# A change to a kernel

A Trainium2 kernel in Tile. Each change is traced through the code before it is run; then its result is given, and at the end why.

## The inputs

From the reference program:

~~~python
D_MODEL = 1024
BATCH = 1
SEQ = 512
DEPTH = 1
D_MIX = D_MODEL
D_HGRN = D_MIX // 2
N_HGRN_HEADS = 4
HGRN_HEAD_DIM = D_HGRN // N_HGRN_HEADS
D_CONV = D_MIX - D_HGRN
N_CONV_GROUPS = 8
CONV_WIDTH = 31
D_FF = 2816
CHUNK = 64
ALPHA = (2.0 * DEPTH) ** 0.25
BETA = (8.0 * DEPTH) ** -0.25
LN_EPS = 1e-5
RMS_EPS = 1e-6
D_IN = 4 * D_HGRN + 2 * D_CONV
kernel_name = 'hgrn2_conformer_conv_hybrid_deepnorm'
_first_inputs = setup_inputs
_narrow_inputs = setup_inputs
~~~

The reference program's inputs, by name, type and shape:

~~~text
x: float32 [1, 512, 1024]
ffn1_w_gate: float32 [1, 1024, 2816]
ffn1_w_up: float32 [1, 1024, 2816]
ffn1_w_down: float32 [1, 2816, 1024]
ln1_g: float32 [1, 1024]
ln1_b: float32 [1, 1024]
w_in: float32 [1, 1024, 3072]
lb_logits: float32 [2, 512]
hgrn_norm_g: float32 [1, 512]
conv_w: float32 [1, 31, 1, 512]
conv_b: float32 [1, 512]
conv_ln_g: float32 [1, 512]
conv_ln_b: float32 [1, 512]
w_out: float32 [1, 1024, 1024]
ln2_g: float32 [1, 1024]
ln2_b: float32 [1, 1024]
ffn2_w_gate: float32 [1, 1024, 2816]
ffn2_w_up: float32 [1, 1024, 2816]
ffn2_w_down: float32 [1, 2816, 1024]
ln3_g: float32 [1, 1024]
ln3_b: float32 [1, 1024]
~~~

## The kernel

This version passes the check below.

~~~python
from collections import deque
import concourse.bass as bass
import concourse.tile as tile
from concourse import mybir
from concourse._compat import with_exitstack
from concourse.masks import make_identity
F32 = mybir.dt.float32
F32R = mybir.dt.float32r
U8 = mybir.dt.uint8
AF = mybir.ActivationFunctionType
ALU = mybir.AluOpType
PSUM = bass.MemoryType.PSUM
P = 128
T = 512
D = 1024
FF = 2816
NT = T // P
NK = D // P
NF = FF // P
NH = 4
NC = 4
CW = 31
ALPHA = 2.0 ** 0.25
LN_EPS = 1e-5
RMS_EPS = 1e-6
MASKED = (1, 2, 4, 8)
COPIED = (16, 32, 64)
V_LB, V_CB, V_CG, V_CBB, V_CW = 0, 8, 12, 16, 20
V_N = V_CW + NC * CW
AHEAD = 4
@with_exitstack
def decoder_layer(ctx, tc, x_tok, x_t, vec, bcast, ng, w_gu1, w_d1, w_i, w_g, w_col, w_o, w_gu2, w_d2, out):
    nc = tc.nc
    const = ctx.enter_context(tc.tile_pool(name="const", bufs=1))
    act = ctx.enter_context(tc.tile_pool(name="act", bufs=1))
    parts = ctx.enter_context(tc.tile_pool(name="parts", bufs=6))
    raws = ctx.enter_context(tc.tile_pool(name="raws", bufs=2))
    small = ctx.enter_context(tc.tile_pool(name="small", bufs=4))
    banks = ctx.enter_context(tc.tile_pool(name="banks", bufs=1, space=PSUM))
    def bank(i, *shape):
        return banks.tile([P, *(shape or (512,))], F32, tag=f"bank{i}", name=f"bank{i}")
    def fetch(src, shape, pieces, lo_engine):
        raw = raws.tile([P, 1024], F32, tag="raw", name="raw")
        hi = parts.tile([P, 1024], F32R, tag="whi", name="whi")
        lo = parts.tile([P, 1024], F32R, tag="wlo", name="wlo")
        n = 1024 // pieces
        for s in (slice(i * n, (i + 1) * n) for i in range(pieces)):
            nc.sync.dma_start(out=raw[:, s], in_=src[:, s])
        for s in (slice(i * n, (i + 1) * n) for i in range(pieces)):
            nc.scalar.copy(hi[:, s], raw[:, s])
            lo_engine.tensor_tensor(lo[:, s], raw[:, s], hi[:, s].bitcast(F32), op=ALU.subtract)
        a, b = shape
        return hi.rearrange("p (a b) -> p a b", a=a), lo.rearrange("p (a b) -> p a b", a=a)
    todo, ready = deque(), deque()
    def ahead(n):
        while todo and len(ready) < n:
            ready.append(fetch(*todo.popleft()))
    def plan(srcs, shape, lo_engine, pieces=1):
        todo.extend((s, shape, pieces, lo_engine) for s in srcs)
    def unit():
        ahead(1 + AHEAD)
        return ready.popleft()
    tok, ch = (2, 512), (NK, P)
    plan([w_gu1[f, s] for f in range(2) for s in range(2)], ch, nc.vector, 4)
    plan([w_gu1[f, s] for f in range(2, NF) for s in range(2)], ch, nc.vector)
    plan([w_d1[h, u] for h in range(2) for u in range(NF // 2)], tok, nc.vector)
    plan([w_col[n] for n in (8, 9, 10, 11)], ch, nc.vector)
    plan([w_col[n] for n in (0, 4, 1, 5, 12, 13)], ch, nc.gpsimd)
    plan([w_i[u] for u in range(4)], tok, nc.gpsimd)
    plan([w_col[n] for n in (14, 15, 2, 6, 3, 7)], ch, nc.gpsimd)
    plan([w_g[u] for u in range(4)], tok, nc.gpsimd)
    plan([w_o[h, u] for h in range(2) for u in (2, 3, 0, 1)], tok, nc.gpsimd)
    plan([w_gu2[f, s] for f in range(NF) for s in range(2)], ch, nc.vector)
    plan([w_d2[h, u] for h in range(2) for u in range(NF // 2)], tok, nc.vector)
    def mm3(ps, lh, ll, rh, rl, first, last):
        nc.tensor.matmul(ps, lhsT=lh, rhs=rh, start=first, stop=False)
        nc.tensor.matmul(ps, lhsT=lh, rhs=rl, start=False, stop=False)
        nc.tensor.matmul(ps, lhsT=ll, rhs=rh, start=False, stop=last)
    xh = act.tile([P, NK, T], F32R, name="xh")
    xl = act.tile([P, NK, T], F32R, name="xl")
    xres = [act.tile([P, D], F32, name=f"xres{i}") for i in range(NT)]
    ident = const.tile([P, P], F32, name="ident")
    negh = const.tile([P, 1], F32, name="negh")
    vecs = const.tile([P, V_N], F32, name="vecs")
    lb = const.tile([P, NH], F32, name="lb")
    oml = const.tile([P, NH], F32, name="oml")
    masks = const.tile([P, len(MASKED) + 1, P], U8, name="masks")
    gain = const.tile([P, D], F32, name="gain")
    bias = const.tile([P, D], F32, name="bias")
    def load_gb(i):
        nc.sync.dma_start(out=gain, in_=bcast[2 * i:2 * i + 1, :].broadcast_to([P, D]))
        nc.sync.dma_start(out=bias, in_=bcast[2 * i + 1:2 * i + 2, :].broadcast_to([P, D]))
    def rstd_of(var, eps, n):
        r = small.tile([P, n], F32, tag=f"rstd{n}", name="rstd")
        nc.gpsimd.tensor_scalar(r, var, eps, None, op0=ALU.add)
        nc.gpsimd.tensor_tensor(r, r, negh.broadcast_to([P, n]) if n > 1 else negh, op=ALU.pow)
        return r
    def transposed(i, b):
        for half in range(2):
            ps = bank(b + half, 4, P)
            for j in range(4):
                k = 4 * half + j
                nc.tensor.transpose(ps[:, j, :], xres[i][:, k * P:(k + 1) * P], ident)
            h = xh[:, 4 * half:4 * half + 4, i * P:(i + 1) * P]
            l = xl[:, 4 * half:4 * half + 4, i * P:(i + 1) * P]
            nc.scalar.copy(h, ps)
            nc.vector.tensor_tensor(l, ps, h.bitcast(F32), op=ALU.subtract)
    def scaled(i):
        nc.gpsimd.tensor_scalar(xres[i], xres[i], ALPHA, 1.0, op0=ALU.mult, op1=ALU.mult)
    def rows_out(ks, per, lhs, accs, factor, late, finish):
        n_units = len(ks) // per
        stats = [small.tile([P, 2, 6], F32, tag="stats", name="stats") for _ in range(NT)]
        for half in range(2):
            acc = [bank(b) for b in accs[half]]
            n_late = late if half else 0
            def part(u, hi, lo, i):
                for j in range(per):
                    n = per * u + j
                    h, l = lhs(ks[n])
                    mm3(acc[i], h[:, i * P:(i + 1) * P], l[:, i * P:(i + 1) * P],
                        hi[:, j, :], lo[:, j, :], n == 0, n == len(ks) - 1)
            for u in range(n_units - n_late):
                hi, lo = unit()
                for i in range(NT):
                    part(u, hi, lo, i)
            if n_late:
                ahead(n_late)
                kept = [(u, *unit_now()) for u in range(n_units - n_late, n_units)]
                ahead(6 - n_late)
            for i in range(NT):
                if n_late:
                    for u, hi, lo in kept:
                        part(u, hi, lo, i)
                    if i == NT - 1:
                        ahead(6)
                z = xres[i][:, half * 512:(half + 1) * 512]
                nc.vector.scalar_tensor_tensor(z, acc[i], factor, z, op0=ALU.mult, op1=ALU.add)
                nc.vector.bn_stats(stats[i][:, half, :], z)
                if half == 1:
                    mv = small.tile([P, 2], F32, tag="mv", name="mv")
                    nc.vector.bn_aggr(mv, stats[i])
                    r = rstd_of(mv[:, 1:2], LN_EPS, 1)
                    for c in range(2):
                        s = slice(c * 512, (c + 1) * 512)
                        nc.vector.scalar_tensor_tensor(xres[i][:, s], xres[i][:, s], mv[:, 0:1], gain[:, s],
                                                       op0=ALU.subtract, op1=ALU.mult)
                    for c in range(2):
                        s = slice(c * 512, (c + 1) * 512)
                        nc.vector.scalar_tensor_tensor(xres[i][:, s], xres[i][:, s], r, bias[:, s],
                                                       op0=ALU.mult, op1=ALU.add)
                    finish(i)
    def unit_now():
        return ready.popleft()
    def columns(ps, hi, lo, sl=slice(0, T)):
        for k in range(NK):
            mm3(ps[:, sl], hi[:, k, :], lo[:, k, :], xh[:, k, sl], xl[:, k, sl], k == 0, k == NK - 1)
    def four_halved(pp):
        ahead(4)
        us = [unit_now() for _ in range(4)]
        for t in range(2):
            for ps, (hi, lo) in zip(pp, us):
                columns(ps, hi, lo, slice(256 * t, 256 * (t + 1)))
        ahead(AHEAD)
    def ffn(finish, interleaved, halved, late):
        with tc.tile_pool(name="ffn", bufs=1) as fp, tc.tile_pool(name="ffn2", bufs=2) as fp2:
            hh = fp.tile([P, NF, T], F32R, name="hh")
            hl = fp.tile([P, NF, T], F32R, name="hl")
            def evacuate(f, pg, pu):
                s = fp2.tile([P, T], F32, tag="s", name="s")
                nc.scalar.activation(s, pg, AF.Silu)
                nc.vector.tensor_tensor(s, pu, s, op=ALU.mult)
                nc.scalar.copy(hh[:, f, :], s)
                nc.vector.tensor_tensor(hl[:, f, :], s, hh[:, f, :].bitcast(F32), op=ALU.subtract)
            start = 0
            if interleaved:
                us = [unit() for _ in range(4)]
                pp = [bank(i) for i in range(4)]
                for k in range(NK):
                    for ps, (hi, lo) in zip(pp, us):
                        mm3(ps, hi[:, k, :], lo[:, k, :], xh[:, k, :], xl[:, k, :], k == 0, k == NK - 1)
                evacuate(0, *pp[:2])
                evacuate(1, *pp[2:])
                start = 2
            elif halved:
                pp = [bank(i) for i in range(4)]
                four_halved(pp)
                evacuate(0, *pp[:2])
                evacuate(1, *pp[2:])
                start = 2
            for f in range(start, NF):
                pp = []
                for s in range(2):
                    hi, lo = unit()
                    ps = bank(2 * (f % 2) + s)
                    columns(ps, hi, lo)
                    pp.append(ps)
                evacuate(f, *pp)
            rows_out(range(NF), 2, lambda k: (hh[:, k, :], hl[:, k, :]),
                     ((4, 5, 6, 7), (0, 1, 2, 3)), 0.5, late, finish)
    with tc.tile_pool(name="first", bufs=4) as fst:
        for k in range(NK):
            r = fst.tile([P, T], F32, tag="xr", name="xr")
            nc.scalar.dma_start(out=r, in_=x_t[:, k, :])
            nc.scalar.copy(xh[:, k, :], r)
            nc.vector.tensor_tensor(xl[:, k, :], r, xh[:, k, :].bitcast(F32), op=ALU.subtract)
            if k == 0:
                ahead(2)
            elif k == 1:
                ahead(4)
        make_identity(nc, ident)
        nc.gpsimd.memset(negh, -0.5)
        nc.gpsimd.dma_start(out=vecs, in_=vec)
        for i in range(NT):
            nc.gpsimd.dma_start(out=xres[i], in_=x_tok[i])
            scaled(i)
        l0, l1 = vecs[:, V_LB:V_LB + NH], vecs[:, V_LB + NH:V_LB + 2 * NH]
        mx = fst.tile([P, NH], F32, name="mx")
        e = fst.tile([P, 2, NH], F32, name="e")
        nc.vector.tensor_tensor(mx, l0, l1, op=ALU.max)
        nc.vector.tensor_tensor(e[:, 0, :], l0, mx, op=ALU.subtract)
        nc.vector.tensor_tensor(e[:, 1, :], l1, mx, op=ALU.subtract)
        nc.scalar.activation(e, e, AF.Exp)
        nc.vector.tensor_tensor(mx, e[:, 0, :], e[:, 1, :], op=ALU.add)
        nc.vector.reciprocal(mx, mx)
        nc.vector.tensor_tensor(lb, e[:, 0, :], mx, op=ALU.mult)
        nc.vector.tensor_scalar(oml, lb, -1.0, 1.0, op0=ALU.mult, op1=ALU.add)
        ones = fst.tile([P, P], F32, name="ones")
        nc.gpsimd.memset(ones, 1.0)
        mf = fst.tile([P, P], F32, name="mf")
        for n, m in enumerate(MASKED):
            nb = P // (2 * m)
            pat = mf.rearrange("p (b h m) -> p b h m", b=nb, h=2)
            nc.gpsimd.affine_select(out=pat, in_=ones.rearrange("p (b h m) -> p b h m", b=nb, h=2),
                                    pattern=[[-2 * m, nb], [0, 2], [0, m]], compare_op=ALU.is_ge,
                                    fill=0.0, base=0, channel_multiplier=1)
            nc.gpsimd.affine_select(out=pat, in_=pat,
                                    pattern=[[2 * m, nb], [0, 2], [0, m]], compare_op=ALU.is_ge,
                                    fill=0.0, base=m - 1, channel_multiplier=-1)
            nc.gpsimd.affine_select(out=pat, in_=pat,
                                    pattern=[[0, nb], [1, 2], [0, m]], compare_op=ALU.is_gt,
                                    fill=0.0, base=0, channel_multiplier=0)
            nc.gpsimd.tensor_copy(masks[:, n, :], mf)
        nc.gpsimd.tensor_copy(masks[:, len(MASKED), :], ident)
    load_gb(0)
    def after(i):
        transposed(i, 4)
        scaled(i)
    ffn(after, True, False, 4)
    with tc.tile_pool(name="mix", bufs=1) as mp, tc.tile_pool(name="mix2", bufs=2) as mp2:
        load_gb(1)
        fq = mp.tile([P, NH, T], F32, name="fq")
        qk = [mp.tile([P, 2, 2, T], F32, name=f"qk{i}") for i in range(2)]
        v = mp.tile([P, NT, 512], F32, name="v")
        gs = mp.tile([P, NT, 512], F32, name="gs")
        c = mp.tile([P, NC, T], F32, name="c")
        ngb = mp.tile([P, 512], F32, name="ngb")
        diag = [mp.tile([P, NT, P], F32, name=f"diag{i}") for i in range(2)]
        off = [mp.tile([P, 768], F32, name=f"off{i}") for i in range(2)]
        ot = mp.tile([P, NT, NH, P], F32, name="ot")
        ss = mp.tile([P, NT, NH], F32, name="ss")
        nc.gpsimd.dma_start(out=ngb, in_=ng.broadcast_to([P, 512]))
        for d in diag:
            nc.gpsimd.memset(d, 0.0)
        at = {(0, 1): 0, (0, 2): 1, (0, 3): 2, (1, 2): 3, (1, 3): 4, (2, 3): 5}
        turn = [0]
        def next_bank():
            turn[0] ^= 1
            return bank(6 + turn[0])
        def rows(evac):
            us = [unit_ahead() for _ in range(4)]
            for i in range(NT):
                ps = next_bank()
                for u, (hi, lo) in enumerate(us):
                    for j in range(2):
                        k = 2 * u + j
                        mm3(ps, xh[:, k, i * P:(i + 1) * P], xl[:, k, i * P:(i + 1) * P],
                            hi[:, j, :], lo[:, j, :], k == 0, k == NK - 1)
                evac(i, ps)
        def unit_ahead():
            ahead(1)
            return ready.popleft()
        def cols():
            hi, lo = unit()
            ps = next_bank()
            columns(ps, hi, lo)
            return ps
        def value(i, ps):
            nc.scalar.copy(v[:, i, :], ps)
        def gate(i, ps):
            nc.scalar.activation(gs[:, i, :], ps, AF.Sigmoid)
            nc.gpsimd.tensor_tensor(gs[:, i, :], gs[:, i, :], ngb, op=ALU.mult)
        def forget_query(h):
            ps = cols()
            s = mp2.tile([P, T], F32, tag="t", name="sg")
            nc.scalar.activation(s, ps, AF.Sigmoid)
            nc.vector.tensor_scalar(fq[:, h, :], s, oml[:, h:h + 1], lb[:, h:h + 1], op0=ALU.mult, op1=ALU.add)
            nc.vector.tensor_scalar(qk[h // 2][:, 1, h % 2, :], fq[:, h, :], -1.0, 1.0, op0=ALU.mult, op1=ALU.add)
            ps = cols()
            nc.scalar.copy(qk[h // 2][:, 0, h % 2, :], ps)
        def gated(n, pg, pv):
            s = mp2.tile([P, T], F32, tag="t", name="sg")
            nc.scalar.activation(s, pg, AF.Sigmoid)
            u = mp.tile([P, T + CW - 1], F32, tag=f"u{n}", name="u")
            nc.gpsimd.memset(u[:, 0:CW - 1], 0.0)
            nc.vector.tensor_tensor(u[:, CW - 1:], pv, s, op=ALU.mult)
            return u
        def convolve(ns, us):
            accs = {n: bank(2 + n % 2) for n in ns}
            for n in ns:
                nc.vector.tensor_scalar(accs[n], us[n][:, 0:T], vecs[:, V_CW + n * CW:V_CW + n * CW + 1],
                                        vecs[:, V_CB + n:V_CB + n + 1], op0=ALU.mult, op1=ALU.add)
            for j in range(1, CW):
                for n in ns:
                    w = V_CW + n * CW + j
                    nc.vector.scalar_tensor_tensor(accs[n], us[n][:, j:j + T], vecs[:, w:w + 1], accs[n],
                                                   op0=ALU.mult, op1=ALU.add)
            for n in ns:
                nc.scalar.copy(c[:, n, :], accs[n])
        nbank = {0: (4, 0), 1: (5, 1)}
        def scores(hp):
            x = qk[hp]
            xf = x.rearrange("p a h t -> p (a h t)")
            q, k = x[:, 0], x[:, 1]
            def score(n, h):
                ps = bank(nbank[h][n % 2], NT, P)
                for g in range(NT):
                    sl = slice(g * P, (g + 1) * P)
                    nc.tensor.matmul(ps[:, g, :], lhsT=k[:, h, sl], rhs=q[:, h, sl], start=True, stop=True)
                return ps
            n = 0
            for h in range(2):
                ps = score(n, h)
                nc.vector.copy_predicated(diag[h], masks[:, len(MASKED):, :].broadcast_to([P, NT, P]), ps)
            f = fq[:, 2 * hp:2 * hp + 2, :]
            nc.vector.tensor_tensor(q, q, f, op=ALU.mult)
            tot = f.rearrange("p h t -> p (h t)")
            for n, m in enumerate(MASKED + COPIED + (128, 256)):
                for h in range(2):
                    if m <= 64:
                        ps = score(n + 1, h)
                        if m in MASKED:
                            nc.vector.copy_predicated(diag[h], masks[:, n:n + 1, :].broadcast_to([P, NT, P]), ps)
                        else:
                            for b in range(0, P, 2 * m):
                                nc.scalar.copy(diag[h][b:b + m, :, b + m:b + 2 * m], ps[b:b + m, :, b + m:b + 2 * m])
                    elif m == 128:
                        ps = bank(nbank[h][(n + 1) % 2], NT, P)
                        for g in (0, 2):
                            nc.tensor.matmul(ps[:, g, :], lhsT=k[:, h, g * P:(g + 1) * P],
                                             rhs=q[:, h, (g + 1) * P:(g + 2) * P], start=True, stop=True)
                        nc.scalar.copy(off[h][:, 0:P], ps[:, 0, :])
                        nc.scalar.copy(off[h][:, 5 * P:6 * P], ps[:, 2, :])
                    else:
                        ps = bank(nbank[h][(n + 1) % 2], 2, 256)
                        for g in (0, 1):
                            nc.tensor.matmul(ps[:, g, :], lhsT=k[:, h, g * P:(g + 1) * P],
                                             rhs=q[:, h, 256:512], start=True, stop=True)
                        nc.scalar.copy(off[h][:, P:5 * P], ps.rearrange("p a b -> p (a b)"))
                if m < 256:
                    nb = 2 * T // (2 * m)
                    part = list(xf.ap[0])
                    ov = bass.AP(tensor=xf.tensor, offset=xf.offset + m, ap=[part, [2 * T - m, 2], [2 * m, nb], [1, m]])
                    tv = bass.AP(tensor=tot.tensor, offset=tot.offset,
                                 ap=[list(tot.ap[0]), [1, 2], [2, nb], [0, m]])
                    nc.vector.tensor_tensor(ov, ov, tv, op=ALU.mult)
                    if m < 128:
                        tt = tot.rearrange("p (b two) -> p b two", two=2)
                        t2 = mp2.tile([P, 512], F32, tag="tot", name="tot")[:, 0:nb]
                        nc.vector.tensor_tensor(t2, tt[:, :, 0], tt[:, :, 1], op=ALU.mult)
                        tot = t2
        def values(hp):
            for h in range(2):
                ps = bank(nbank[h][0], NT, P)
                for i in range(NT):
                    for j in range(i + 1):
                        s = diag[h][:, i, :] if i == j else off[h][:, at[j, i] * P:(at[j, i] + 1) * P]
                        nc.tensor.matmul(ps[:, i, :], lhsT=s, rhs=v[:, j, (2 * hp + h) * P:(2 * hp + h + 1) * P],
                                         start=(j == 0), stop=(j == i))
                nc.scalar.copy(ot[:, :, 2 * hp + h, :], ps)
                for i in range(NT):
                    sq = mp2.tile([P, P], F32, tag="sq", name="sq")
                    nc.scalar.activation(sq, ps[:, i, :], AF.Square, accum_out=ss[:, i, 2 * hp + h:2 * hp + h + 1])
        def norm_gate(hp, b):
            hs = slice(2 * hp, 2 * hp + 2)
            ms = small.tile([P, NT, 2], F32, tag="ms", name="ms")
            nc.vector.tensor_scalar(ms, ss[:, :, hs], 1.0 / P, None, op0=ALU.mult)
            r = rstd_of(ms.rearrange("p a b -> p (a b)"), RMS_EPS, 2 * NT)
            for h in range(2):
                n = 2 * hp + h
                for i in range(NT):
                    nc.vector.scalar_tensor_tensor(ot[:, i, n, :], ot[:, i, n, :], r[:, 2 * i + h:2 * i + h + 1],
                                                   gs[:, i, n * P:(n + 1) * P], op0=ALU.mult, op1=ALU.mult)
                ps = bank(b[h], NT, P)
                for i in range(NT):
                    nc.tensor.transpose(ps[:, i, :], ot[:, i, n, :], ident)
                flat = ps.rearrange("p a b -> p (a b)")
                nc.scalar.copy(ah[:, n, :], flat)
                nc.vector.tensor_tensor(al[n], flat, ah[:, n, :].bitcast(F32), op=ALU.subtract)
        def conv_norm():
            for i in range(NT):
                ps = bank(2, 4, P)
                for n in range(NC):
                    nc.tensor.transpose(ps[:, n, :], c[:, n, i * P:(i + 1) * P], ident)
                stt = small.tile([P, 6], F32, tag="cst", name="cst")
                nc.vector.bn_stats(stt, ps.rearrange("p a b -> p (a b)"))
                mv = small.tile([P, 2], F32, tag="mv", name="mv")
                nc.vector.bn_aggr(mv, stt)
                r = rstd_of(mv[:, 1:2], LN_EPS, 1)
                cn = mp2.tile([P, 4, P], F32, tag="t", name="cn")
                nc.vector.tensor_scalar(cn, ps, mv[:, 0:1], r, op0=ALU.subtract, op1=ALU.mult)
                p2 = bank(3, 4, P)
                for n in range(NC):
                    nc.tensor.transpose(p2[:, n, :], cn[:, n, :], ident)
                nc.scalar.copy(c[:, :, i * P:(i + 1) * P], p2)
            for n in range(NC):
                nc.scalar.activation(c[:, n, :], c[:, n, :], AF.Silu, bias=vecs[:, V_CBB + n:V_CBB + n + 1],
                                     scale=vecs[:, V_CG + n:V_CG + n + 1])
                nc.scalar.copy(bh[:, n, :], c[:, n, :])
                nc.vector.tensor_tensor(bl[:, n, :], c[:, n, :], bh[:, n, :].bitcast(F32), op=ALU.subtract)
        first = [bank(i) for i in (6, 7, 0, 1)]
        four_halved(first)
        us = [gated(0, *first[:2]), gated(1, *first[2:])]
        forget_query(0)
        forget_query(1)
        scores(0)
        convolve((0, 1), us)
        us.append(gated(2, cols(), cols()))
        rows(value)
        values(0)
        us.append(gated(3, cols(), cols()))
        forget_query(2)
        forget_query(3)
        scores(1)
        convolve((2, 3), us)
        ah = mp.tile([P, NH, T], F32R, tag="qk0", name="ah")
        al = [mp.tile([P, T + CW - 1], F32R, tag=f"u{h}", name=f"al{h}")[:, 0:T] for h in range(NH)]
        bh = mp.tile([P, NC, T], F32R, tag="fq", name="bh")
        bl = mp.tile([P, NC, T], F32R, tag="qk1", name="bl")
        conv_norm()
        rows(gate)
        norm_gate(0, (2, 3))
        values(1)
        norm_gate(1, (4, 5))
        def after_mix(i):
            transposed(i, 6)
            scaled(i)
        rows_out((4, 5, 6, 7, 0, 1, 2, 3), 2,
                 lambda k: (ah[:, k, :], al[k]) if k < NH else (bh[:, k - NH, :], bl[:, k - NH, :]),
                 ((2, 3, 6, 7), (0, 1, 4, 5)), 1.0, 4, after_mix)
    load_gb(2)
    def store(i):
        for c in range(2):
            s = slice(c * 512, (c + 1) * 512)
            nc.sync.dma_start(out=out[i * P:(i + 1) * P, s], in_=xres[i][:, s])
    ffn(store, False, True, 4)
def kernel(**inputs):
    import numpy as np
    import concourse.bacc as bacc
    from concourse.bass_utils import run_bass_kernel_spmd
    a = {n: np.asarray(v) for n, v in inputs.items()}
    def gate_up(g, u):
        w = np.stack([g[0], u[0]]).reshape(2, NK, P, NF, P)
        return w.transpose(3, 0, 2, 1, 4).reshape(NF, 2, P, NK * P)
    def down(w, n):
        return w.reshape(n, 2, P, 2, 512).transpose(3, 0, 2, 1, 4).reshape(2, n, P, 1024)
    def rows(w):
        return w.reshape(4, 2, P, 512).transpose(0, 2, 1, 3).reshape(4, P, 1024)
    x = a["x"][0]
    w_in = a["w_in"][0]
    wq, wf, wi, wg, wv, wc = (w_in[:, 512 * i:512 * (i + 1)] for i in range(6))
    both = np.stack([wc.reshape(D, NC, P), wv.reshape(D, NC, P)], 2).reshape(D, D)
    col = np.concatenate([wf, wq, both], 1).reshape(NK, P, 16, P).transpose(2, 1, 0, 3).reshape(16, P, NK * P)
    per = lambda v: v.reshape(-1, P).T
    vec = np.concatenate(
        [per(a["lb_logits"].reshape(-1)), per(a["conv_b"]), per(a["conv_ln_g"]), per(a["conv_ln_b"]),
         a["conv_w"].reshape(CW, NC, P).transpose(2, 1, 0).reshape(P, NC * CW)], 1)
    arrays = {
        "x_tok": x.reshape(NT, P, D),
        "x_t": x.reshape(T, NK, P).transpose(2, 1, 0),
        "vec": vec,
        "bcast": np.concatenate([a[n] for n in ("ln1_g", "ln1_b", "ln2_g", "ln2_b", "ln3_g", "ln3_b")], 0),
        "ng": a["hgrn_norm_g"].reshape(1, 512),
        "w_gu1": gate_up(a["ffn1_w_gate"], a["ffn1_w_up"]),
        "w_d1": down(a["ffn1_w_down"][0], NF // 2),
        "w_i": rows(wi),
        "w_g": rows(wg),
        "w_col": col,
        "w_o": down(a["w_out"][0], NC),
        "w_gu2": gate_up(a["ffn2_w_gate"], a["ffn2_w_up"]),
        "w_d2": down(a["ffn2_w_down"][0], NF // 2),
    }
    arrays = {n: np.ascontiguousarray(v) for n, v in arrays.items()}
    nc = bacc.Bacc("TRN2", target_bir_lowering=False, num_devices=1)
    args = [nc.dram_tensor(n, v.shape, mybir.dt.from_np(v.dtype), kind="ExternalInput").ap() for n, v in arrays.items()]
    res = nc.dram_tensor("out", (T, D), F32, kind="ExternalOutput").ap()
    with tile.TileContext(nc) as tc:
        decoder_layer(tc, *args, res)
    r = run_bass_kernel_spmd(nc, [arrays], core_ids=[0])
    return r.results[0]["out"].reshape(1, T, D)
~~~

## The check

Each version is built for the chip and then run in the instruction-level simulator with its race detector on. The run must end, and the outputs must be finite and agree with the reference within bounds. A version can fail by a data race, a semaphore race, a deadlock, NaN or inf, wrong values, a read of memory that it has not written, or a refusal by the build. The simulator fills memory that was never written with NaN and refuses most reads of bytes that still belong to an earlier tile. Tile gives a tile its slot at its first write; tiles of one tag take their slots in the order in which the code first writes them, while other ready work may be reordered; a deadlock over slots is found when the kernel is built.

## Change 1, to the kernel above

~~~diff
--- before.py
+++ after.py
@@ -1,4 +1,5 @@
 from collections import deque
+from itertools import chain
 import concourse.bass as bass
 import concourse.tile as tile
 from concourse import mybir
@@ -28,6 +29,8 @@
 V_LB, V_CB, V_CG, V_CBB, V_CW = 0, 8, 12, 16, 20
 V_N = V_CW + NC * CW
 AHEAD = 4
+PE = mybir.EngineType.PE
+MM3, IDLE, IDLE_NORM = 0.65, 1.9, 2.0
 @with_exitstack
 def decoder_layer(ctx, tc, x_tok, x_t, vec, bcast, ng, w_gu1, w_d1, w_i, w_g, w_col, w_o, w_gu2, w_d2, out):
     nc = tc.nc
@@ -267,7 +270,8 @@
             turn[0] ^= 1
             return bank(6 + turn[0])
         def rows(evac):
-            us = [unit_ahead() for _ in range(4)]
+            ahead(4)
+            us = [unit_now() for _ in range(4)]
             for i in range(NT):
                 ps = next_bank()
                 for u, (hi, lo) in enumerate(us):
@@ -275,36 +279,59 @@
                         k = 2 * u + j
                         mm3(ps, xh[:, k, i * P:(i + 1) * P], xl[:, k, i * P:(i + 1) * P],
                             hi[:, j, :], lo[:, j, :], k == 0, k == NK - 1)
+                        yield MM3
+                if i == NT - 1:
+                    ahead(AHEAD)
                 evac(i, ps)
-        def unit_ahead():
-            ahead(1)
-            return ready.popleft()
-        def cols():
+        def cols(evac):
             hi, lo = unit()
             ps = next_bank()
-            columns(ps, hi, lo)
-            return ps
+            for k in range(NK):
+                mm3(ps, hi[:, k, :], lo[:, k, :], xh[:, k, :], xl[:, k, :], k == 0, k == NK - 1)
+                yield MM3
+            evac(ps)
+        def run(steps):
+            for _ in steps:
+                pass
+        def weave(main, fill):
+            owed = 0.0
+            for idle in main:
+                owed += idle
+                while owed > 0.0:
+                    t = next(fill, None)
+                    if t is None:
+                        owed = 0.0
+                        break
+                    owed -= t
         def value(i, ps):
             nc.scalar.copy(v[:, i, :], ps)
         def gate(i, ps):
             nc.scalar.activation(gs[:, i, :], ps, AF.Sigmoid)
             nc.gpsimd.tensor_tensor(gs[:, i, :], gs[:, i, :], ngb, op=ALU.mult)
         def forget_query(h):
-            ps = cols()
-            s = mp2.tile([P, T], F32, tag="t", name="sg")
-            nc.scalar.activation(s, ps, AF.Sigmoid)
-            nc.vector.tensor_scalar(fq[:, h, :], s, oml[:, h:h + 1], lb[:, h:h + 1], op0=ALU.mult, op1=ALU.add)
-            nc.vector.tensor_scalar(qk[h // 2][:, 1, h % 2, :], fq[:, h, :], -1.0, 1.0, op0=ALU.mult, op1=ALU.add)
-            ps = cols()
-            nc.scalar.copy(qk[h // 2][:, 0, h % 2, :], ps)
-        def gated(n, pg, pv):
+            def forget(ps):
+                s = mp2.tile([P, T], F32, tag="t", name="sg")
+                nc.scalar.activation(s, ps, AF.Sigmoid)
+                f = fq[:, h, :]
+                nc.vector.tensor_scalar(f, s, oml[:, h:h + 1], lb[:, h:h + 1], op0=ALU.mult, op1=ALU.add)
+                nc.vector.tensor_scalar(qk[h // 2][:, 1, h % 2, :], f, -1.0, 1.0, op0=ALU.mult, op1=ALU.add)
+            def query(ps):
+                nc.scalar.copy(qk[h // 2][:, 0, h % 2, :], ps)
+            return chain(cols(forget), cols(query))
+        us = {}
+        def gate_of(n, pg):
             s = mp2.tile([P, T], F32, tag="t", name="sg")
             nc.scalar.activation(s, pg, AF.Sigmoid)
-            u = mp.tile([P, T + CW - 1], F32, tag=f"u{n}", name="u")
-            nc.gpsimd.memset(u[:, 0:CW - 1], 0.0)
-            nc.vector.tensor_tensor(u[:, CW - 1:], pv, s, op=ALU.mult)
-            return u
-        def convolve(ns, us):
+            us[n] = mp.tile([P, T + CW - 1], F32, tag=f"u{n}", name="u")
+            nc.gpsimd.memset(us[n][:, 0:CW - 1], 0.0)
+            return s
+        def value_of(n, s, pv):
+            nc.vector.tensor_tensor(us[n][:, CW - 1:], pv, s, op=ALU.mult)
+        def gated(n):
+            got = []
+            yield from cols(lambda ps: got.append(gate_of(n, ps)))
+            yield from cols(lambda ps: value_of(n, got[0], ps))
+        def convolve(ns):
             accs = {n: bank(2 + n % 2) for n in ns}
             for n in ns:
                 nc.vector.tensor_scalar(accs[n], us[n][:, 0:T], vecs[:, V_CW + n * CW:V_CW + n * CW + 1],
@@ -327,47 +354,51 @@
                     sl = slice(g * P, (g + 1) * P)
                     nc.tensor.matmul(ps[:, g, :], lhsT=k[:, h, sl], rhs=q[:, h, sl], start=True, stop=True)
                 return ps
-            n = 0
-            for h in range(2):
-                ps = score(n, h)
-                nc.vector.copy_predicated(diag[h], masks[:, len(MASKED):, :].broadcast_to([P, NT, P]), ps)
+            both = [score(0, h) for h in range(2)]
             f = fq[:, 2 * hp:2 * hp + 2, :]
             nc.vector.tensor_tensor(q, q, f, op=ALU.mult)
+            for h in range(2):
+                nc.vector.copy_predicated(diag[h], masks[:, len(MASKED):, :].broadcast_to([P, NT, P]), both[h])
+            yield IDLE
             tot = f.rearrange("p h t -> p (h t)")
             for n, m in enumerate(MASKED + COPIED + (128, 256)):
-                for h in range(2):
-                    if m <= 64:
-                        ps = score(n + 1, h)
-                        if m in MASKED:
-                            nc.vector.copy_predicated(diag[h], masks[:, n:n + 1, :].broadcast_to([P, NT, P]), ps)
-                        else:
-                            for b in range(0, P, 2 * m):
-                                nc.scalar.copy(diag[h][b:b + m, :, b + m:b + 2 * m], ps[b:b + m, :, b + m:b + 2 * m])
-                    elif m == 128:
-                        ps = bank(nbank[h][(n + 1) % 2], NT, P)
+                if m <= 64:
+                    both = [score(n + 1, h) for h in range(2)]
+                else:
+                    both = [bank(nbank[h][(n + 1) % 2], NT, P) for h in range(2)]
+                for h, ps in enumerate(both):
+                    if m == 128:
                         for g in (0, 2):
                             nc.tensor.matmul(ps[:, g, :], lhsT=k[:, h, g * P:(g + 1) * P],
                                              rhs=q[:, h, (g + 1) * P:(g + 2) * P], start=True, stop=True)
+                    elif m == 256:
+                        for g in (0, 1):
+                            nc.tensor.matmul(ps[:, 2 * g:2 * g + 2, :], lhsT=k[:, h, g * P:(g + 1) * P],
+                                             rhs=q[:, h, 256:512], start=True, stop=True)
+                if m < 256:
+                    nb = 2 * T // (2 * m)
+                    ov = bass.AP(tensor=xf.tensor, offset=xf.offset + m,
+                                 ap=[list(xf.ap[0]), [2 * T - m, 2], [2 * m, nb], [1, m]])
+                    tv = bass.AP(tensor=tot.tensor, offset=tot.offset,
+                                 ap=[list(tot.ap[0]), [1, 2], [2, nb], [0, m]])
+                    nc.vector.tensor_tensor(ov, ov, tv, op=ALU.mult)
+                if m < 128:
+                    tt = tot.rearrange("p (b two) -> p b two", two=2)
+                    t2 = mp2.tile([P, 512], F32, tag="tot", name="tot")[:, 0:nb]
+                    nc.vector.tensor_tensor(t2, tt[:, :, 0], tt[:, :, 1], op=ALU.mult)
+                    tot = t2
+                for h, ps in enumerate(both):
+                    if m in MASKED:
+                        nc.vector.copy_predicated(diag[h], masks[:, n:n + 1, :].broadcast_to([P, NT, P]), ps)
+                    elif m <= 64:
+                        for b in range(0, P, 2 * m):
+                            nc.scalar.copy(diag[h][b:b + m, :, b + m:b + 2 * m], ps[b:b + m, :, b + m:b + 2 * m])
+                    elif m == 128:
                         nc.scalar.copy(off[h][:, 0:P], ps[:, 0, :])
                         nc.scalar.copy(off[h][:, 5 * P:6 * P], ps[:, 2, :])
                     else:
-                        ps = bank(nbank[h][(n + 1) % 2], 2, 256)
-                        for g in (0, 1):
-                            nc.tensor.matmul(ps[:, g, :], lhsT=k[:, h, g * P:(g + 1) * P],
-                                             rhs=q[:, h, 256:512], start=True, stop=True)
                         nc.scalar.copy(off[h][:, P:5 * P], ps.rearrange("p a b -> p (a b)"))
-                if m < 256:
-                    nb = 2 * T // (2 * m)
-                    part = list(xf.ap[0])
-                    ov = bass.AP(tensor=xf.tensor, offset=xf.offset + m, ap=[part, [2 * T - m, 2], [2 * m, nb], [1, m]])
-                    tv = bass.AP(tensor=tot.tensor, offset=tot.offset,
-                                 ap=[list(tot.ap[0]), [1, 2], [2, nb], [0, m]])
-                    nc.vector.tensor_tensor(ov, ov, tv, op=ALU.mult)
-                    if m < 128:
-                        tt = tot.rearrange("p (b two) -> p b two", two=2)
-                        t2 = mp2.tile([P, 512], F32, tag="tot", name="tot")[:, 0:nb]
-                        nc.vector.tensor_tensor(t2, tt[:, :, 0], tt[:, :, 1], op=ALU.mult)
-                        tot = t2
+                yield IDLE
         def values(hp):
             for h in range(2):
                 ps = bank(nbank[h][0], NT, P)
@@ -401,6 +432,7 @@
                 ps = bank(2, 4, P)
                 for n in range(NC):
                     nc.tensor.transpose(ps[:, n, :], c[:, n, i * P:(i + 1) * P], ident)
+                yield IDLE_NORM
                 stt = small.tile([P, 6], F32, tag="cst", name="cst")
                 nc.vector.bn_stats(stt, ps.rearrange("p a b -> p (a b)"))
                 mv = small.tile([P, 2], F32, tag="mv", name="mv")
@@ -419,28 +451,30 @@
                 nc.vector.tensor_tensor(bl[:, n, :], c[:, n, :], bh[:, n, :].bitcast(F32), op=ALU.subtract)
         first = [bank(i) for i in (6, 7, 0, 1)]
         four_halved(first)
-        us = [gated(0, *first[:2]), gated(1, *first[2:])]
-        forget_query(0)
-        forget_query(1)
-        scores(0)
-        convolve((0, 1), us)
-        us.append(gated(2, cols(), cols()))
-        rows(value)
-        values(0)
-        us.append(gated(3, cols(), cols()))
-        forget_query(2)
-        forget_query(3)
-        scores(1)
-        convolve((2, 3), us)
-        ah = mp.tile([P, NH, T], F32R, tag="qk0", name="ah")
-        al = [mp.tile([P, T + CW - 1], F32R, tag=f"u{h}", name=f"al{h}")[:, 0:T] for h in range(NH)]
-        bh = mp.tile([P, NC, T], F32R, tag="fq", name="bh")
-        bl = mp.tile([P, NC, T], F32R, tag="qk1", name="bl")
-        conv_norm()
-        rows(gate)
-        norm_gate(0, (2, 3))
-        values(1)
-        norm_gate(1, (4, 5))
+        for n in (0, 1):
+            value_of(n, gate_of(n, first[2 * n]), first[2 * n + 1])
+        run(forget_query(0))
+        run(forget_query(1))
+        with tc.manual_schedule(engines={PE}):
+            fill = chain(gated(2), gated(3), rows(value))
+            weave(scores(0), fill)
+            run(fill)
+            values(0)
+            run(forget_query(2))
+            run(forget_query(3))
+            fill = rows(gate)
+            weave(scores(1), fill)
+            convolve((0, 1))
+            convolve((2, 3))
+            values(1)
+            ah = mp.tile([P, NH, T], F32R, tag="qk0", name="ah")
+            al = [mp.tile([P, T + CW - 1], F32R, tag=f"u{h}", name=f"al{h}")[:, 0:T] for h in range(NH)]
+            bh = mp.tile([P, NC, T], F32R, tag="fq", name="bh")
+            bl = mp.tile([P, NC, T], F32R, tag="qk1", name="bl")
+            weave(conv_norm(), fill)
+            run(fill)
+            norm_gate(0, (0, 1))
+            norm_gate(1, (4, 5))
         def after_mix(i):
             transposed(i, 6)
             scaled(i)
~~~

### Trace

1. The diff, hunk by hunk.
   - Imports: `chain` is added.
   - Constants: `PE`, `MM3`, `IDLE` and `IDLE_NORM` are added.
   - `rows` becomes a generator. It takes four units by `ahead(4)` and `unit_now()`, uses banks 6/7, and calls `ahead(AHEAD)` on the last token tile.
   - `cols(evac)` becomes a generator with eight yields and an evacuation callback. It takes one unit from `ready` (tags `whi`, `wlo`).
   - `run` and `weave` are new drivers.
   - `forget_query` and `gated` are built on `cols`. `gated` is split into `gate_of` and `value_of` with a dict `us` (tags `t`, `u{n}`).
   - `scores` becomes a generator. Both heads' products come first, then the in-place scaling of `qk`, then the evacuations of banks 4, 0, 5, 1. The m = 256 output is written as `ps[:, 2 * g:2 * g + 2, :]`.
   - `conv_norm` gains a yield after its first four transposes into bank 2.
   - The driver sequence is reordered under `tc.manual_schedule(engines={PE})`, and `norm_gate(0, ...)` moves to banks 0/1.

2. Line offsets show whether anything else moved. Hunk 1 adds one line and hunk 2 adds two, so the next hunk should be shifted by three. Its header is `-267,7 +270,8`, a shift of three. The `plan(...)` lines lie between and are therefore unchanged. This matters because every weight unit is popped from one FIFO whose order is fixed by those lines.

3. Units used before the mixer.
   - `w_gu1` plans 4 + 40 = 44 units. The first `ffn` takes 4 in the interleaved part and 20 × 2 in the loop, 44 in all.
   - `w_d1` plans 22. `rows_out` has `n_units = 22 // 2 = 11` per half, 22 in all, the late ones through `unit_now()`.
   - The next unit at the mixer is therefore `w_col[8]`.

4. Units inside the mixer up to the weave. The planned order from here is
   `w_col` 8, 9, 10, 11 | 0, 4, 1, 5, 12, 13 | `w_i` 0..3 | `w_col` 14, 15, 2, 6, 3, 7 | `w_g` 0..3.
   `four_halved(first)` takes 8, 9, 10, 11, and `gate_of`/`value_of` use banks 6, 7 and 0, 1 as pairs, as before. `run(forget_query(0))` takes 0 then 4. `run(forget_query(1))` takes 1 then 5. All four have shape `ch = (8, 128)`, which fits `hi[:, k, :]` for k = 0..7. No fault so far.

5. Does the new fill order match the queue? The line is `fill = chain(gated(2), gated(3), rows(value))`. `gated(2)` runs two `cols`, which pop 12 and 13 and match. `gated(3)` comes next, and its first `cols` executes `hi, lo = unit()`. The front of `ready` is then `w_i[0]`, since `plan([w_i[u] for u in range(4)], tok, nc.gpsimd)` follows 12, 13 in the queue. The passing code had `rows(value)` at this point, with `gated(3)` after it. `unit()` has no key or lookup that could choose 14 instead: `ahead` does `todo.popleft()` and `unit` does `ready.popleft()`.

6. Shapes of that unit. `fetch` returns `hi.rearrange("p (a b) -> p a b", a=a)` with (a, b) = (2, 512), so `hi` is [128, 2, 512]. In `cols`, trip k = 0 calls `mm3(ps, hi[:, 0, :], lo[:, 0, :], xh[:, 0, :], xl[:, 0, :], True, False)`.
   - Stationary operand: [128, 512].
   - Moving operand: [128, 512].
   - Output `ps`: [128, 512].
   By the Trainium skill's tensor engine page the product is `lhsT.T @ rhs`, which would need 512 output rows, and the stationary operand is 128×128. The output has 128 partitions, and no tile may have more. The operand is illegal. Even if it were taken, trip k = 2 would index `hi[:, 2, :]` in a dimension of size 2, which cannot be formed either.

7. Is this code reached, and when? `weave(scores(0), fill)` pays 1.9 per yield in steps of 0.65.
   - Yield 1: three steps, owed about -0.05.
   - Yield 5: 9.5 / 0.65 = 14.6, so 15 steps in all.
   - Yield 6: 11.4 / 0.65 = 17.5, so 18 steps.
   `gated(2)` gives 16 yields. The 17th `next` finishes its evacuation and enters `gated(3)`, at yield 6, which is the m = 16 trip of `scores(0)` (yield 1 precedes the loop, then m = 1, 2, 4, 8, 16). Had the weave been too short, `run(fill)` would reach it anyway. There is no data-dependent branch, so the illegal matmul is traced every time.

8. Could something stop earlier or differently? `tc.manual_schedule` is a builder call whose definition is not printed, so nothing is concluded from it. Scheduling, slot deadlocks and the simulator come only after the trace of the whole `TileContext` body, so none of them can precede a refusal while tracing.

9. The scores reorder. The in-place `tensor_tensor` on `q` now follows both `score` calls for the same step. The matmuls read `q` before the write in program order, and Tile tracks that WAR. `tot` is read by the scaling before the next `t2` replaces it. The AP `ov` covers the same elements as before. For m = 256, `ps[:, 2 * g:2 * g + 2, :]` is 256 contiguous columns at 256·g, the same bytes as the old `[2, 256]` view. Whether its [128, 2, 128] form against a [128, 256] rhs is accepted is not settled by printed lines, but it is traced only at the last trip of `scores`, after step 7's point.

10. The reads of `us` in `convolve`. `us[0]` to `us[3]` are written by `value_of` before `convolve((0, 1))` and `convolve((2, 3))` in program order, and banks 2/3 are reused by tag in that order. The late tiles `ah`, `al`, `bh`, `bl` take tags `qk0`, `u0..u3`, `fq`, `qk1` after `scores(1)` and both convolutions have read the old tenants. That closes on order.

11. The misfeed continues past `gated(3)`. `rows(value)` would pop `w_i[2]`, `w_i[3]`, `w_col[14]`, `w_col[15]`, with `hi[:, j, :]` only 128 wide for the last two against a 512-wide bank. This is a second shape mismatch from the same cause, met later.

12. Weighing. The certain and earliest fault is the order of units: `gated(3)` receives `w_i[0]`, shaped (2, 512), where an (8, 128) unit is needed. Had the shapes agreed, the result would be wrong values, but a 512-column stationary operand is no legal matmul, and index 2 of a size-2 dimension follows it. The forecast is that the build refuses the kernel while tracing, on the first matmul of `gated(3)`, before any race, deadlock or value can be seen.

Verdict before the run: the build refuses it (chance of passing: 2 in 100).

### Result

The version was refused by the build.

~~~text
AssertionError: matmul output partition dimension mismatch: expected 512 (lhsT free dimension), but got 128
  line 301, in weave: t = next(fill, None)
  line 332, in gated: yield from cols(lambda ps: got.append(gate_of(n, ps)))
  line 290, in cols: mm3(ps, hi[:, k, :], lo[:, k, :], xh[:, k, :], xl[:, k, :], k == 0, k == NK - 1)
  line 79, in mm3: nc.tensor.matmul(ps, lhsT=lh, rhs=rh, start=first, stop=False)
~~~

## Trying a fix

Step 5 found this fault. The 512 is the free size of `hi[:, 0, :]` of `w_i[0]`, popped by the first `cols` of `gated(3)`; the 128 is the partition count of `ps`. The `fill = chain(...)` line must follow the planned order, with `rows(value)` second.

~~~diff
--- before.py
+++ after.py
@@ -457,5 +457,5 @@
         run(forget_query(1))
         with tc.manual_schedule(engines={PE}):
-            fill = chain(gated(2), gated(3), rows(value))
+            fill = chain(gated(2), rows(value), gated(3))
             weave(scores(0), fill)
             run(fill)
~~~

Now `gated(2)` pops 12 and 13, `rows(value)` pops `w_i` 0 to 3, `gated(3)` pops 14 and 15, then both `forget_query` calls take 2, 6, 3, 7 and `rows(gate)` takes `w_g`. Every shape agrees, and six weight slots suffice in program order. What remains open is the `[128, 2, 128]` output view at m = 256 and the manual PE schedule, both hidden so far; passing is likely. Chance of passing: 87 in 100.

The patched version passed the check.

The run confirms that the patched order of pops builds and passes, with the m = 256 view and `tc.manual_schedule` in place; the patched version was not run on a chip. It cures the fault. It gives up weaving `gated(3)` into `scores(0)`: the 30 steps paid for cover `gated(2)` and 14 of `rows(value)`. The try's "with `rows(value)` second" holds only for the `plan` lines as they stand: moving 14 and 15 ahead of `w_i` in them would also match the orders.

## Why change 1 failed

Two rules decide the case. A weight queue popped without a key, as in `ahead` and `unit`, has to be filled in the order in which its consumers pop it; this comes from the kernel's code. A matmul's output has as many partitions as its stationary operand has columns; this comes from the message and agrees with the Trainium skill's tensor engine page. Before the change, calling `rows(value)` between the groups for `gated(2, ...)` and `gated(3, ...)` kept the two orders equal.

On a chip. The build refuses this version, so no program exists and nothing reaches a chip.

The trace in hindsight. The cause was reached. Step 5 decided it by setting the chain beside the plan order, and step 6 gave the operand shape. Recounts agree: 44 and 22 units before the mixer, 16 yields in `gated(2)`, and 18 steps by yield 6, the m = 16 trip. Step 11's second mismatch was not run in the failing version and is absent from the patched version, where `rows(value)` gets `w_i` 0 to 3. The pass also settles, for the check, step 9's doubt about `ps[:, 2 * g:2 * g + 2, :]` against a 256-column rhs, and step 8's open `tc.manual_schedule`, since the repair leaves both unchanged.

To carry over. When a change reorders either what is planned into one unkeyed FIFO or the consumers that pop from it, write the planned order beside the new order of pops, and compare both the tensor and the shape at each pop.
